# A change to a kernel

A Trainium2 kernel in raw Bass. Each change is traced through the code before it is run; then its result is given, and at the end why.

## The inputs

From the reference program:

~~~python
D_MODEL = 1024
BATCH = 1
SEQ = 256
DEPTH = 2
HEAD_DIM = 64
N_Q_HEADS = 8
N_KV_HEADS = 2
GQA_GROUP = N_Q_HEADS // N_KV_HEADS
ATTN_WIDTH = N_Q_HEADS * HEAD_DIM
KV_WIDTH = N_KV_HEADS * HEAD_DIM
WINDOW = 128
BLOCK = 128
CONV_WIDTH = D_MODEL - ATTN_WIDTH
CONV_KERNEL = 31
IN_PROJ_WIDTH = ATTN_WIDTH + 2 * KV_WIDTH + 2 * CONV_WIDTH
D_FF_DENSE = 2816
N_EXPERTS = 8
TOP_K = 2
D_FF_EXPERT = 3584
N_DENSE = (DEPTH + 1) // 2
N_MOE = DEPTH // 2
NORM_EPS = 1e-6
kernel_name = "hybrid_swa_sink_conformer_moe"
_drawn_inputs = setup_inputs
def setup_inputs(seed: int = 0) -> dict:
    key = jax.random.key(seed)
    ks = jax.random.split(key, 24)
    f32 = jnp.float32
    nrm = lambda k, shape, scale: jax.random.normal(k, shape, f32) * scale
    return {
        "x": nrm(ks[0], (BATCH, SEQ, D_MODEL), 1.0),
        "attn_norm_g": 1.0 + nrm(ks[1], (DEPTH, D_MODEL), 0.02),
        "w_in": nrm(ks[2], (DEPTH, D_MODEL, IN_PROJ_WIDTH), D_MODEL ** -0.5),
        "q_norm_g": 1.0 + nrm(ks[3], (DEPTH, HEAD_DIM), 0.02),
        "k_norm_g": 1.0 + nrm(ks[4], (DEPTH, HEAD_DIM), 0.02),
        "sinks": nrm(ks[5], (DEPTH, N_Q_HEADS), 0.5),
        "conv_w": nrm(ks[6], (DEPTH, CONV_KERNEL, CONV_WIDTH), CONV_KERNEL ** -0.5),
        "conv_b": nrm(ks[7], (DEPTH, CONV_WIDTH), 0.02),
        "conv_ln_g": 1.0 + nrm(ks[8], (DEPTH, CONV_WIDTH), 0.02),
        "conv_ln_b": nrm(ks[9], (DEPTH, CONV_WIDTH), 0.02),
        "w_out": nrm(ks[10], (DEPTH, D_MODEL, D_MODEL), D_MODEL ** -0.5),
        "ffn_norm_g": 1.0 + nrm(ks[11], (DEPTH, D_MODEL), 0.02),
        "dense_w_gate": nrm(ks[12], (N_DENSE, D_MODEL, D_FF_DENSE), D_MODEL ** -0.5),
        "dense_w_up": nrm(ks[13], (N_DENSE, D_MODEL, D_FF_DENSE), D_MODEL ** -0.5),
        "dense_w_down": nrm(ks[14], (N_DENSE, D_FF_DENSE, D_MODEL), D_FF_DENSE ** -0.5),
        "w_router": nrm(ks[15], (N_MOE, D_MODEL, N_EXPERTS), D_MODEL ** -0.5),
        "moe_w_gate": nrm(ks[16], (N_MOE, N_EXPERTS, D_MODEL, D_FF_EXPERT), D_MODEL ** -0.5),
        "moe_w_up": nrm(ks[17], (N_MOE, N_EXPERTS, D_MODEL, D_FF_EXPERT), D_MODEL ** -0.5),
        "moe_w_down": nrm(ks[18], (N_MOE, N_EXPERTS, D_FF_EXPERT, D_MODEL), D_FF_EXPERT ** -0.5),
    }
def setup_inputs(seed=0):
    import zlib
    import numpy as np
    out = dict(_drawn_inputs(seed))
    spreads = {}
    factors = {'q_norm_g': 3.058, 'k_norm_g': 5.324, 'sinks': 2.879}
    for name, (base, spread) in spreads.items():
        noise = np.random.default_rng([zlib.crc32(name.encode()), seed]).standard_normal(out[name].shape)
        drawn = base * np.exp(spread * noise) if base else spread * noise
        out[name] = __import__('jax').numpy.asarray(drawn.astype(out[name].dtype))
    for name, factor in factors.items():
        out[name] = (out[name] * factor).astype(out[name].dtype)
    return out
~~~

## The kernel

This version passes the check below. Parts that the changes do not touch are left out, as marked.

~~~python
from contextlib import ExitStack
import concourse.bass as bass
from concourse import mybir
F32 = mybir.dt.float32
F32R = mybir.dt.float32r
I32 = mybir.dt.int32
ALU = mybir.AluOpType
ACT = mybir.ActivationFunctionType
AX = mybir.AxisListType
P = 128
WINDOW = 128
RAW_RING = 6
# ... lines 13 to 15 left out
def hybrid_trunk(nc, x, attn_norm_g, w_in, q_norm_g, k_norm_g, sinks, conv_w, conv_b, conv_ln_g,
                 conv_ln_b, w_out, ffn_norm_g, dense_w_gate, dense_w_up, dense_w_down,
                 w_router, moe_w_gate, moe_w_up, moe_w_down, out):
    _, S, D = x.shape
    L, _, IN_W = w_in.shape
    HD = q_norm_g.shape[1]
    NH = sinks.shape[1]
    TAPS, CW = conv_w.shape[1], conv_w.shape[2]
    AW = NH * HD
    KVW = (IN_W - AW - 2 * CW) // 2
    NKV = KVW // HD
    DFF = dense_w_gate.shape[2]
    NE, EFF = moe_w_gate.shape[1], moe_w_gate.shape[3]
    NB = S // P
    KC = D // P
    CC = CW // P
    HP = NH // 2
    PAD = TAPS - 1
    QUAD = 32
# ... lines 35 to 42 stand in the diff
    DG = DFF // 256
    EG = EFF // 512
    S_FRONT = [0, FRONT_SLOTS + 3 * DG]
    S_DENSE = FRONT_SLOTS
# ... lines 47 to 52 left out
    with ExitStack() as ctx:
        def sb(name, shape, dt=F32):
            return ctx.enter_context(nc.sbuf_tensor(name, shape, dt))
        def sem(name):
            return ctx.enter_context(nc.semaphore(name))
        raw = sb("raw", [P, RAW_RING, SLOT])
# ... lines 59 to 67 stand in the diff
        v_sb = sb("v_sb", [P, NB, KVW])
        sc0 = sb("sc0", [P, NH, P + 1])
        work_a = sb("work_a", [P, 3072])
        work_b = sb("work_b", [P, NH * (2 * P + 1)])
# ... lines 72 to 75 left out
        mean_w = sb("mean_w", [P, P])
        tri = sb("tri", [P, P])
        pcol = sb("pcol", [P, 3, L, CC])
        taps = sb("taps", [P, L, TG, CC, 4])
        mask = sb("mask", [P, QUAD])
        qkg = sb("qkg", [P, 2, L])
        sink_b = sb("sink_b", [P, L, NH])
        eps_t = sb("eps_t", [P, 1])
# ... lines 84 to 91 left out
        wr = sb("wr", [P, KC, NE])
# ... lines 93 to 116 left out
        ps = ctx.enter_context(nc.psum_tensor("ps", [P, 8, 512], F32))
        MAX_OVER = (2 * S) // (P + 1)
        y_dram = nc.dram_tensor("y_slots", ((NE + MAX_OVER) * P, D), F32, kind="Internal").ap()
        zero_r = sb("zero_r", [P, P], F32R)
        CONST_LOADS = 16 * (3 + 4)
# ... lines 122 to 131 stand in the diff
        kdup = work_a[:, 512:1024].rearrange("p (b g r d) -> p b g r d", b=NB, g=NKV, r=2)
# ... lines 133 to 139 stand in the diff
        wconv = gnorm[:, :, :].rearrange("p h (i g m) -> p h i g m", i=TG, g=4)
        pT = work_a[:, :].rearrange("p (m h q) -> p m h q", m=3, h=NH)
        sc1 = work_b[:, :].rearrange("p (h s) -> p h s", h=NH)
        scores = [sc0[:, :, :], sc1]
        onehot = work_b[:, 0:NB * NE * P].rearrange("p (b e c) -> p b e c", b=NB, e=NE)
        hT_plain = work_a[:, 0:KC * S].rearrange("p (k t) -> p k t", k=KC)
        y_sb = work_a[:, 0:D]
        silu_t = work_a[:, 2048:2560]
        prod_t = work_a[:, 2560:3072]
        xg = [t.rearrange("p k (r c) -> p k r c", r=2) for t in hT]
        y_rows = raw[:, 0:4, 0:D]
# ... lines 151 to 161 left out
        w_used = sem("w_used")
# ... lines 163 to 168 left out
        rstd_done = sem("rstd_done")
        h_done = sem("h_done")
        h_turned = sem("h_turned")
        hT_high_done = sem("hT_high_done")
# ... lines 173 to 179 stand in the diff
        qk_sq_done = sem("qk_sq_done")
        v_done = sem("v_done")
        qk_ss_done = sem("qk_ss_done")
        qk_rms_done = sem("qk_rms_done")
# ... lines 184 to 188 left out
        max_done = sem("max_done")
# ... lines 190 to 196 left out
        cat_high_done = sem("cat_high_done")
        cat_low_done = sem("cat_low_done")
        ln_sum = sem("ln_sum")
        ln_step = sem("ln_step")
        ln_sq_done = sem("ln_sq_done")
        ln_sd_done = sem("ln_sd_done")
# ... lines 203 to 230 left out
        w_in_v = w_in.rearrange("l (k p) n -> l p k n", p=P)
# ... lines 232 to 240 left out
        VAL, GATE = AW + 2 * KVW, AW + 2 * KVW + CW
# ... lines 242 to 260 left out
        def _(sp):
            def load(s, src, k, i=None, per=0):
                if s >= RAW_RING:
                    sp.wait_ge(w_low_done, at(i, per, s - RAW_RING + 1))
                if i is not None:
                    sp.sem_inc(slot_claimed, 1)
                sp.dma_start(raw_slot(s, k), src).then_inc(landed[s % RAW_RING], 16)
            def front(l):
                b = S_FRONT[l]
                for j in range(2):
                    load(b + j, w_in_v[l, :, 4 * j:4 * j + 4, 0:512], 4)
# ... lines 272 to 287 stand in the diff
            def dense_down(s, row, i=None):
                load(s, dd_v[:, bass.ds(row, 2), :], 2, i, 6)
            def gate_up(s, e, g, i, per, half=(0, 1)):
                for n in half:
                    v = (eg_v, eu_v)[n]
                    for j in range(2):
                        load(s + 2 * n + j, v[e, :, 4 * j:4 * j + 4, 512 * g:512 * g + 512], 4, i, per)
            def down(s, e, g, i, per):
                for j in range(2):
                    load(s + j, ed_v[e, :, 4 * g + 2 * j:4 * g + 2 * j + 2, :], 2, i, per)
            def expert_steps(s, experts, following, i, per):
                groups = [(e, g) for e in experts for g in range(EG)]
                for n, (e, g) in enumerate(groups):
# ... lines 301 to 306 left out
            def constants():
                for r, v in enumerate((conv_b, conv_ln_g, conv_ln_b)):
                    sp.dma_start(vec_rows[L * CC * r:L * CC * (r + 1), :], v.rearrange("l (c p) -> (l c) p", p=P)).then_inc(consts_loaded, 16)
                for r in range(2):
                    for n, g in enumerate((q_norm_g, k_norm_g)):
                        sp.dma_start(vec_rows[VEC + n * L:VEC + (n + 1) * L, r * HD:(r + 1) * HD], g).then_inc(consts_loaded, 16)
                for l in range(L):
                    sp.dma_start(sink_b[:, l, :], bcast(sinks[l])).then_inc(sinks_loaded, 16)
                sp.dma_start(wr[:, :, :], w_router.rearrange("o (k p) e -> p (o k) e", p=P)).then_inc(sinks_loaded, 16)
            sp.dma_start(xr[:, 0, :], x_v[:, 0, :]).then_inc(x_loaded[0], 16)
# ... lines 317 to 324 stand in the diff
                    dense_down(S_DENSE + 4 + 3 * u, i * 4 + 2 * u, i)
            dense_down(S_DENSE + 3 * DG - 1, 2 * (DG - 1))
# ... lines 327 to 334 stand in the diff
                expert_steps(S_OVER + 4, (e,), None, m, OVER)
            with sp.Fori(0, NE // 2 - 1) as i:
                expert_steps(S_MOE + 4, (i * 2, i * 2 + 1), (i * 2 + 2, 0), i, PAIR)
            expert_steps(S_MOE + 4 + (NE // 2 - 1) * PAIR, (NE - 2, NE - 1), None, None, 0)
            overflow_passes(sp, passes_in_all(sp), one_pass)
            for t in range(NB):
                sp.wait_ge(combined, 2 * t + 2)
                sp.dma_start(out_v[:, t, :], xr[:, t, :]).then_inc(out_stored, 16)
            sp.wait_ge(out_stored, 16 * NB)
        @block.gpsimd
        def _(pool):
# ... lines 346 to 370 left out
            for l in range(L):
                for i in range(TG):
                    n = min(4, TAPS - 4 * i)
                    pool.dma_start(tap_rows[CG * i:CG * (i + 1), l, 0:QUAD * n].rearrange("g (j c) -> g j c", j=n),
                                   conv_w[l, 4 * i:4 * i + n, :].rearrange("j (g c) -> g j c", c=QUAD)).then_inc(taps_loaded, 16)
            def conv(l):
                pool.wait_ge(h_done, 4 * l + 2)
                pool.wait_ge(prm_ready, 4)
                for c in range(CC):
                    if c > 1:
                        pool.wait_ge(conv_done, CC * l + c - 1)
                    pool.tensor_tensor(wconv[:, c % 2], mask[:, :].unsqueeze(1).unsqueeze(1).to_broadcast([P, TG, 4, QUAD]),
                                       taps[:, l, :, c, :].unsqueeze(3).to_broadcast([P, TG, 4, QUAD]), ALU.mult).then_inc(wconv_built, 1)
                pool.wait_ge(conv_done, CC * (l + 1))
# ... lines 385 to 387 left out
            pool.memset(cacc[:, :, :], 0.0).then_inc(pool_consts, 1)
            pool.wait_ge(pool_consts, 13)
            for m in range(MAX_OVER):
                pool.dma_start(y_dram[(NE + m) * P:(NE + m + 1) * P, :], cacc[:, :, :].rearrange("p c t -> p (c t)")).then_inc(zeros_stored, 16)
# ... lines 392 to 411 left out
        def _(act):
            def high(s, i=None, per=0):
                act.wait_ge(landed[s % RAW_RING], at(i, per // RAW_RING * 16, 16 * (s // RAW_RING + 1)))
                if s >= PART_RING:
                    act.wait_ge(w_used, at(i, per, s - PART_RING + 1))
                act.activation(w_part[0][:, s % PART_RING, :], raw[:, s % RAW_RING, :], ACT.Copy).then_inc(w_high_done, 1)
            def norm(q, slots, split=True):
                for b in range(NB):
# ... lines 420 to 425 left out
                    act.activation(rms[:, q, b:b + 1], ss[:, q, b:b + 1], ACT.Sqrt, scale=1.0 / D, bias=eps_t[:, :]).then_inc(rms_done, 1)
                for j in range(KC // 2):
# ... lines 428 to 430 left out
                    src = ps[:, j, :].rearrange("p (k t) -> p k t", k=2)
                    if split:
                        act.activation(hT[0][:, 2 * j:2 * j + 2, :], src, ACT.Copy).then_inc(hT_high_done, 1)
                    else:
# ... lines 435 to 441 stand in the diff
                act.activation(warm[:, tables[0] - 1:tables[0]], eps_t[:, :], function)
            def front(l):
                b = S_FRONT[l]
# ... lines 445 to 450 left out
                act.wait_ge(w_used, b + 2)
                act.activation(q_sq, ps[:, 0:2, :], ACT.Square).then_inc(qk_sq_done, 1)
                high(b + 4)
                act.wait_ge(w_used, b + 3)
                kv = ps[:, 2, :].rearrange("p (b n) -> p b n", b=NB)
                act.activation(k_sq, kv[:, :, 0:KVW], ACT.Square).then_inc(qk_sq_done, 1)
                act.activation(v_sb[:, :, :], kv[:, :, KVW:2 * KVW], ACT.Copy).then_inc(v_done, 1)
# ... lines 458 to 472 stand in the diff
                    act.wait_ge(max_done, NB * l + t + 1)
                    for h in range(NH):
                        act.activation(scores[t][:, h, :], scores[t][:, h, :], ACT.Exp, bias=mx[:, t, h:h + 1],
# ... lines 476 to 486 stand in the diff
                conv_copy(l, 0)
# ... lines 488 to 503 stand in the diff
                for c in range(CC):
                    act.activation(cacc[:, c, :], cacc[:, c, :], ACT.Silu, scale=pcol[:, 1, l, c:c + 1],
                                   bias=pcol[:, 2, l, c:c + 1]).then_inc(silu_c, 1)
                    if c % 2:
                        act.wait_ge(silu_c, CC * l + c + 1)
                        act.activation(cat[0][:, CC + c - 1:CC + c + 1, :], cacc[:, c - 1:c + 1, :], ACT.Copy).then_inc(cat_high_done, 1)
                load_table(ACT.Sqrt)
            def gather_high(i, per, e):
                for j in range(2):
                    act.wait_ge(gathered, at(i, 2 * per, 2 * e + j + 1))
                    act.activation(xg[0][:, 4 * j:4 * j + 4, e % 2, :], ps[:, (3, 6)[j], :].rearrange("p (k c) -> p k c", k=4), ACT.Copy).then_inc(xg_high_done, 1)
            def expert_steps(s, n, e, experts, following, i, pers):
                per_s, per_n, per_e = pers
                for k in range(experts * EG):
# ... lines 518 to 522 left out
                    act.activation(act_part[0][:, k % 2, :], ps[:, 2, :], ACT.Copy).then_inc(act_high_done, 1)
                    if not last:
                        high(t + 3, i, per_s)
                        act.wait_ge(w_used, at(i, per_s, t + 2))
# ... lines 527 to 533 left out
                    if k % EG == EG - 1:
                        x_ = e + k // EG
                        act.wait_ge(w_used, at(i, per_s, t + (2 if last else 6)))
                        act.wait_ge(y_free, at(i, per_e, x_ + 1))
                        act.activation(y_sb, ps[:, 4:6, :].rearrange("p a n -> p (a n)"), ACT.Copy).then_inc(y_copied, 1)
# ... lines 539 to 545 left out
            act.wait_ge(w_used, b + 1)
# ... lines 547 to 549 left out
            act.activation(act_part[0][:, 0, :], prod_t, ACT.Copy).then_inc(act_high_done, 1)
            high(b + 4)
            with act.Fori(0, (DG - 1) // 2) as i:
                for u in range(2):
                    t = b + 2 + 3 * u
                    act.wait_ge(w_used, at(i, 6, t + 1))
# ... lines 556 to 559 left out
                    act.activation(act_part[0][:, 1 - u, :], prod_t, ACT.Copy).then_inc(act_high_done, 1)
# ... lines 561 to 570 left out
            act.wait_ge(w_used, S_MOE + 2)
# ... lines 572 to 577 left out
            def one_pass(e, m):
# ... lines 579 to 582 left out
                act.wait_ge(w_used, at(m, OVER, S_OVER + 2))
# ... lines 584 to 589 left out
        def _(dve):
# ... lines 591 to 595 left out
            def low(s, i=None, per=0):
                dve.wait_ge(w_high_done, at(i, per, s + 1))
                r, q = s % RAW_RING, s % PART_RING
                dve.tensor_tensor(w_part[1][:, q, :], raw[:, r, :], w_part[0][:, q, :], ALU.subtract).then_inc(w_low_done, 1)
            def norm(q, slots, split=True):
                if q > 0:
                    for b in range(NB):
                        if b == 0:
# ... lines 604 to 610 stand in the diff
                    link(dve.reciprocal(rstd[:, q, b:b + 1], rms[:, q, b:b + 1]))
                    dve.wait_ge(gain_loaded[q % 2], 16 * (q // 2 + 1))
                    dve.scalar_tensor_tensor(out=h_td[:, b, :], in0=xr[:, b, :], scalar=rstd[:, q, b:b + 1],
                                             in1=gnorm[:, q % 2, :], op0=ALU.mult, op1=ALU.mult).then_inc(h_done, 1)
                if split:
                    for j in range(KC // 2):
                        if q == 0 and j % 2 == 0:
                            low(slots[j // 2])
                        dve.wait_ge(hT_high_done, 4 * q + j + 1)
                        dve.tensor_tensor(hT[1][:, 2 * j:2 * j + 2, :], ps[:, j, :].rearrange("p (k t) -> p k t", k=2),
                                          hT[0][:, 2 * j:2 * j + 2, :], ALU.subtract).then_inc(hT_low_done, 1)
                if q > 0:
                    for slot in slots:
                        low(slot)
            def bias_and_max(l, t):
# ... lines 626 to 629 left out
                for h in range(NH):
                    m = head_place(h)
                    raw_s = ps[:, T1_BANK[m // per_bank] if t else 2 + m // per_bank, m % per_bank * n:(m % per_bank + 1) * n]
                    dve.scalar_tensor_tensor(out=scores[t][:, h, 0:n], in0=ndist[:, 2 * P - n:2 * P], scalar=2.0 ** (-8.0 * (h + 1) / NH),
                                             in1=raw_s, op0=ALU.mult, op1=ALU.add).then_inc(biased, 1)
# ... lines 635 to 637 left out
                dve.tensor_scalar(mx[:, t, :], mx[:, t, :], -1.0, None, ALU.mult).then_inc(max_done, 1)
            def normalise(l, t):
# ... lines 640 to 642 left out
                dve.tensor_tensor(scores[t][:, :, 0:n], scores[t][:, :, 0:n],
                                  pinv[:, t, :].unsqueeze(2).to_broadcast([P, NH, n]), ALU.mult).then_inc(probs_done, 1)
            def front(l):
                b = S_FRONT[l]
                if l == 0:
                    norm(0, (0, 1))
                    low(2)
                else:
                    norm(2, (b + 2,))
                low(b + 3)
                dve.wait_ge(qk_sq_done, 2 * l + 1)
                dve.tensor_reduce(qkss[:, 0:NB * NH], q_sq.rearrange("p b (h d) -> p (b h) d", d=HD), AX.X, ALU.add).then_inc(qk_ss_done, 1)
                low(b + 4)
                dve.wait_ge(qk_sq_done, 2 * l + 2)
                dve.tensor_reduce(qkss[:, NB * NH:], k_sq.rearrange("p b (h d) -> p (b h) d", d=HD), AX.X, ALU.add).then_inc(qk_ss_done, 1)
                dve.wait_ge(qk_rms_done, l + 1)
                link(dve.reciprocal(qkr[:, :], qkr[:, :]))
                kr = qkr[:, NB * NH:].rearrange("p (b g) -> p b g", b=NB).unsqueeze(3).to_broadcast([P, NB, NKV, HD])
                k_ps = ps[:, 2, :].rearrange("p (b m d) -> p b m d", b=NB, d=HD)[:, :, 0:NKV, :]
                for r in range(2):
                    dve.tensor_tensor(kdup[:, :, :, r, :], k_ps, kr, ALU.mult).then_inc(qk_ready, 1)
                q3 = q_n.rearrange("p b (h d) -> p (b h) d", d=HD)
                dve.tensor_tensor(q3, ps[:, 0:2, :].rearrange("p b (h d) -> p (b h) d", d=HD),
                                  qkr[:, 0:NB * NH].unsqueeze(2).to_broadcast([P, NB * NH, HD]), ALU.mult).then_inc(qk_ready, 1)
                if l == 0:
                    dve.wait_ge(prm_turned, 1)
                    dve.tensor_copy(taps[:, :, :, :, :].rearrange("p l i c g -> p (l i c g)"), ps[:, 3, 0:L * P]).then_inc(prm_ready, 1)
                    dve.tensor_copy(pcol[:, :, :, :].rearrange("p v l c -> p (v l c)"), ps[:, 3, L * P:L * P + VEC]).then_inc(prm_ready, 1)
# ... lines 671 to 694 stand in the diff
                low(b + 10)
                for c in range(0, CC, 2):
                    dve.wait_ge(cat_high_done, 4 * l + 3 + c // 2)
                    dve.tensor_tensor(cat[1][:, CC + c:CC + c + 2, :], cacc[:, c:c + 2, :], cat[0][:, CC + c:CC + c + 2, :], ALU.subtract).then_inc(cat_low_done, 1)
            def route():
                dve.wait_ge(routed, 1)
                link(dve.tensor_copy(lg[:, :, :], ps[:, 4, 0:NB * NE].rearrange("p (b e) -> p b e", b=NB)))
                mine = lg[:, :, :].unsqueeze(3).to_broadcast([P, NB, NE, NE])
                other = lg[:, :, :].unsqueeze(2).to_broadcast([P, NB, NE, NE])
                dve.tensor_tensor(cmp_a[:, :, :, :], other, mine, ALU.is_gt)
                link(dve.tensor_tensor(cmp_b[:, :, :, :], other, mine, ALU.is_equal))
                link(dve.tensor_tensor(cmp_b[:, :, :, :], cmp_b[:, :, :, :], tri8[:, :, :].unsqueeze(1).to_broadcast([P, NB, NE, NE]), ALU.mult))
# ... lines 707 to 712 left out
                for r in range(2):
                    link(dve.tensor_tensor(tmp8[:, r], selr[:, r], lg[:, :, :], ALU.mult))
                link(dve.tensor_reduce(top_l[:, :, :], tmp8[:, :, :, :], AX.X, ALU.add))
                dve.tensor_tensor(zt[:, :], top_l[:, 1], top_l[:, 0], ALU.subtract).then_inc(zdiff_done, 1)
                dve.wait_ge(counted, 1)
                link(dve.tensor_copy(pos[:, :, :], ps[:, 5, 0:NB * NE].rearrange("p (b e) -> p b e", b=NB)))
                link(dve.scalar_tensor_tensor(out=possel[:, :, :], in0=pos[:, :, :], scalar=1.0, in1=sel[:, :, :], op0=ALU.add, op1=ALU.mult))
                link(dve.tensor_scalar(possel[:, :, :], possel[:, :, :], -1.0, None, ALU.add))
                for e0, e1 in ((0, 1), (1, NE)):
                    for b in range(NB):
                        dve.tensor_tensor(onehot[:, b, e0:e1], iota_c[:, :].unsqueeze(1).to_broadcast([P, e1 - e0, P]),
                                          possel[:, b, e0:e1].unsqueeze(2).to_broadcast([P, e1 - e0, P]), ALU.is_equal).then_inc(onehot_done, 1)
            def place():
                link(dve.tensor_scalar(over_f[:, :], ps[:, 5, NB * NE:(NB + 1) * NE], float(P), None, ALU.is_gt))
                link(dve.tensor_copy(over_i[:, :], over_f[:, :]))
                link(dve.tensor_tensor(cmp_a[:, 0], tri8[:, :, :], over_f[:, :].unsqueeze(1).to_broadcast([P, NE, NE]), ALU.mult))
# ... lines 729 to 745 left out
            def gather_low(i, per, e):
                for j in range(2):
                    dve.wait_ge(xg_high_done, at(i, 2 * per, 2 * e + j + 1))
                    dst = xg[1][:, 4 * j:4 * j + 4, e % 2, :]
                    dve.tensor_tensor(dst, ps[:, (3, 6)[j], :].rearrange("p (k c) -> p k c", k=4),
                                      xg[0][:, 4 * j:4 * j + 4, e % 2, :], ALU.subtract).then_inc(xg_low_done, 1)
            def expert_steps(s, n, e, experts, following, i, pers):
                per_s, per_n, per_e = pers
                for k in range(experts * EG):
# ... lines 755 to 759 left out
                    dve.tensor_tensor(act_part[1][:, k % 2, :], ps[:, 2, :], act_part[0][:, k % 2, :], ALU.subtract).then_inc(act_low_done, 1)
# ... lines 761 to 767 left out
                    dve.wait_ge(w_used, at(i, per_s, t + 4))
                    dve.wait_ge(silu_done, at(i, per_n, DG + n + k + 2))
                    dve.tensor_tensor(prod_t, ps[:, 1, :], silu_t, ALU.mult).then_inc(prod_done, 1)
                    low(t + 6, i, per_s)
                    low(t + 7, i, per_s)
            dve.memset(eps_t[:, :], EPS).then_inc(dve_consts, 1)
            dve.memset(ones[:, :], 1.0).then_inc(dve_consts, 1)
            dve.memset(mean_w[:, :], 1.0 / CW).then_inc(dve_consts, 1)
            dve.memset(hpad[:, :, 0:PAD], 0.0).then_inc(dve_consts, 1)
            dve.memset(hpad[:, :, PAD + S:], 0.0).then_inc(dve_consts, 1)
            dve.memset(tap_rows[3 * QUAD:4 * QUAD, :, 3 * QUAD:4 * QUAD], 0.0).then_inc(dve_consts, 1)
            dve.memset(zero_r[:, :].bitcast(F32), 0.0).then_inc(dve_consts, 1)
            dve.wait_ge(ident_ready, 2)
            dve.tensor_reduce(mask[:, :], ident[:, :].rearrange("p (j c) -> p c j", c=QUAD), AX.X, ALU.add).then_inc(prm_ready, 1)
# ... lines 782 to 786 left out
            dve.wait_ge(w_used, b + 2)
            dve.wait_ge(silu_done, 1)
            dve.tensor_tensor(prod_t, ps[:, 1, :], silu_t, ALU.mult).then_inc(prod_done, 1)
            dve.wait_ge(act_high_done, 1)
            dve.tensor_tensor(act_part[1][:, 0, :], prod_t, act_part[0][:, 0, :], ALU.subtract).then_inc(act_low_done, 1)
            low(b + 4)
            with dve.Fori(0, (DG - 1) // 2) as i:
                for u in range(2):
                    t = b + 2 + 3 * u
                    low(t + 3, i, 6)
                    dve.wait_ge(w_used, at(i, 6, t + 2))
                    dve.wait_ge(silu_done, at(i, 2, u + 2))
                    dve.wait_ge(act_low_done, at(i, 2, u + 1))
                    dve.tensor_tensor(prod_t, ps[:, 2 * (1 - u) + 1, :], silu_t, ALU.mult).then_inc(prod_done, 1)
                    low(t + 4, i, 6)
                    dve.wait_ge(act_high_done, at(i, 2, u + 2))
                    dve.tensor_tensor(act_part[1][:, 1 - u, :], prod_t, act_part[0][:, 1 - u, :], ALU.subtract).then_inc(act_low_done, 1)
# ... lines 804 to 813 left out
            dve.wait_ge(w_used, S_MOE + 4)
            dve.wait_ge(silu_done, DG + 1)
            dve.tensor_tensor(prod_t, ps[:, 1, :], silu_t, ALU.mult).then_inc(prod_done, 1)
# ... lines 817 to 821 left out
            def one_pass(e, m):
                dve.tensor_scalar(pos[:, :, :], possel[:, :, :], -float(P), None, ALU.add).then_inc(shifted, 1)
                dve.wait_ge(shifted, m + 1)
                for b in range(NB):
                    dve.tensor_tensor(onehot[:, b], iota_c[:, :].unsqueeze(1).to_broadcast([P, NE, P]),
                                      pos[:, b, :].unsqueeze(2).to_broadcast([P, NE, P]), ALU.is_equal).then_inc(onehot_done, 1)
# ... lines 828 to 832 left out
                dve.wait_ge(w_used, at(m, OVER, S_OVER + 4))
                dve.wait_ge(silu_done, at(m, EG, DG + NE * EG + 1))
                dve.tensor_tensor(prod_t, ps[:, 1, :], silu_t, ALU.mult).then_inc(prod_done, 1)
# ... lines 836 to 838 left out
            for b in range(NB):
                for r in range(2):
# ... lines 841 to 843 left out
                    dve.scalar_tensor_tensor(out=xr[:, b, :], in0=y_rows[:, 2 * r + b, :], scalar=top_w[:, r, b:b + 1],
                                             in1=xr[:, b, :], op0=ALU.mult, op1=ALU.add).then_inc(combined, 1)
        @block.tensor
        def _(pe):
            def mm(out_, lhsT, rhs, start, stop=False):
                return pe.matmul(out_, lhsT, rhs, start=start, stop=stop, skip_group_check=True)
            def terms(out_, tokens, tidx, weights, widx, start, stop, weights_move=True):
                for n, (a, w) in enumerate(TERMS):
                    x_ = tokens[a][tidx]
                    w_ = weights[w][widx]
                    lhsT, rhs = (x_, w_) if weights_move else (w_, x_)
                    last = mm(out_, lhsT, rhs, start and n == 0, stop and n == 2)
                return last
            def slot(s, k, i=None, per=0):
                pe.wait_ge(w_low_done, at(i, per, s + 1))
                return [part_slot(0, s, k), part_slot(1, s, k)]
            def order(last_slot):
                return [(0, 0), (0, 1), (1, 0), (1, 1)] if last_slot else [(0, 0), (1, 0), (0, 1), (1, 1)]
            def norm_turn(q):
                for b in range(NB):
                    pe.wait_ge(h_done, 2 * q + b + 1)
                    for k in range(KC):
                        last = pe.transpose(ps[:, k // 2, (k % 2) * S + b * P:(k % 2) * S + (b + 1) * P],
# ... lines 867 to 869 left out
            def front(l):
                b = S_FRONT[l]
                norm_turn(2 * l)
                for j in range(2):
                    w = slot(b + j, 4)
                    pe.wait_ge(hT_low_done, 8 * l + 2 * j + 2)
                    for k in range(4):
                        for t in range(NB):
                            last = terms(ps[:, t, :], hT, (slice(None), 4 * j + k, slice(t * P, (t + 1) * P)), w, (slice(None), k, slice(None)),
                                         j == 0 and k == 0, j == 1 and k == 3)
                    last.then_inc(w_used, 1)
                w = slot(b + 2, 8)
                for k in range(8):
                    for t in range(NB):
                        last = terms(ps[:, 2, t * 2 * KVW:(t + 1) * 2 * KVW], hT, (slice(None), k, slice(t * P, (t + 1) * P)), w, (slice(None), k, slice(None)),
                                     k == 0 and t == 0, k == 7)
                last.then_inc(w_used, 1)
                if l == 0:
                    pe.wait_ge(consts_loaded, CONST_LOADS)
                    pe.wait_ge(taps_loaded, 16 * L * TG)
# ... lines 890 to 905 stand in the diff
                for t in range(NB):
                    for g in range(NKV):
                        last = pe.transpose(ps[:, 3, g * S + t * P:g * S + (t + 1) * P], kdup[:, t, g].rearrange("p r d -> p (r d)"), ident[:, :])
                last.then_inc(qk_turned, 1)
                pe.wait_ge(qk_ready, 3 * l + 3)
                for t in range(NB):
# ... lines 912 to 939 stand in the diff
                    last.then_inc(p_turned, 1)
                def attend(t):
                    pe.wait_ge(pT_done, 3 * l + (1, 3)[t])
# ... lines 943 to 980 stand in the diff
                project(2)
                pe.wait_ge(cat_low_done, 4 * l + 4)
                project(3)
            def dense_gate_up(s, u, i=None):
                for m in range(2):
                    w = slot(s + m, 8, i, 6)
                    for f in range(2):
                        for k in range(KC):
                            last = terms(ps[:, 2 * u + m, f * S:(f + 1) * S], hT, (slice(None), k, slice(None)), w, (slice(None), k, slice(f * P, (f + 1) * P)),
                                         f == 0 and k == 0, k == KC - 1, weights_move=False)
                    last.then_inc(w_used, 1)
            def dense_down(s, u, start, stop, i=None):
                w = slot(s, 2, i, 6)
                a = [t[:, u, :].rearrange("p (f t) -> p f t", f=2) for t in act_part]
                for t, f in order(stop):
                    for hf in range(2):
                        last = terms(ps[:, 4 + 2 * t + hf, :], a, (slice(None), f, slice(t * P, (t + 1) * P)), w, (slice(None), f, slice(hf * 512, (hf + 1) * 512)),
# ... lines 998 to 1000 left out
                last.then_inc(w_used, 1)
            def gather(i, per, e, e_reg):
                for j in range(2):
                    for k in range(4):
                        for b in range(NB):
                            last = mm(ps[:, (3, 6)[j], k * P:(k + 1) * P], h_td[:, b, (4 * j + k) * P:(4 * j + k + 1) * P],
                                      onehot[:, b, e_reg, :], k == 0 and b == 0, b == 1)
                    last.then_inc(gathered, 1)
            def gate_up(s, r, i, per):
                for m in range(2):
                    for j in range(2):
                        w = slot(s + 2 * m + j, 4, i, per)
                        for k in range(4):
                            last = terms(ps[:, m, :], xg, (slice(None), 4 * j + k, r, slice(None)), w, (slice(None), k, slice(None)),
                                         j == 0 and k == 0, j == 1 and k == 3)
                        last.then_inc(w_used, 1)
# ... lines 1017 to 1020 left out
            def expert_steps(s, n, e, experts, following, i, pers, e_reg):
                per_s, per_n, per_e = pers
                for k in range(experts * EG):
# ... lines 1024 to 1037 left out
                    for j in range(2):
# ... lines 1039 to 1044 left out
                        last.then_inc(w_used, 1)
# ... lines 1046 to 1078 left out
            mm(ps[:, 5, 2 * NE:3 * NE], ones[:, :], sel[:, 1, :], False, True).then_inc(counted, 1)
# ... lines 1080 to 1117 left out
~~~

## The check

Each version is built for the chip and then run in the instruction-level simulator with its race detector on. The run must end, and the outputs must be finite and agree with the reference within bounds. A version can fail by a data race, a semaphore race, a deadlock, NaN or inf, wrong values, a read of memory that it has not written, or a refusal by the build. The simulator fills memory that was never written with NaN and refuses most reads of bytes that still belong to an earlier tile.

## Change 1, to the kernel above

~~~diff
--- before.py
+++ after.py
@@ -35,8 +35,7 @@
     TG = (TAPS + 3) // 4
     CG = CW // QUAD
     REP = S + 4 * (TG - 1)
-    OUT_BANK = (0, 6)
-    T1_BANK = (0, 1, 6, 7)
+    T1_BANK = (0, 1, 4, 6)
     EPS = 1e-6
     assert NB == 2 and KC == 8 and CC == 4 and HD == 64 and NKV == 2 and NH == 8 and L == 2
     FRONT_SLOTS = 11
@@ -59,9 +58,9 @@
         w_part = [sb("w_high", [P, PART_RING, SLOT], F32R), sb("w_low", [P, PART_RING, SLOT], F32R)]
         xr = sb("xr", [P, NB, D])
         h_td = sb("h_td", [P, NB, D])
-        hT_both = sb("hT_both", [P, CG * REP], F32R)
+        hT_both = sb("hT_both", [P, 2 * KC * S], F32R)
         cat = [sb("cat_high", [P, KC, S], F32R), sb("cat_low", [P, KC, S], F32R)]
-        act_part = [sb("act_high", [P, 2, 512], F32R), sb("act_low", [P, 2, 512], F32R)]
+        act_both = sb("act_both", [P, CG // 2 * REP], F32R)
         gnorm = sb("gnorm", [P, 2, D])
         hpad = sb("hpad", [P, CC, PAD + S + 2])
         cacc = sb("cacc", [P, CC, S])
@@ -122,10 +121,10 @@
         DVE_CONSTS = 7
         GATHER_AT = 3
         h_flat = h_td[:, :, :].rearrange("p b d -> p (b d)")
-        sig = h_flat[:, 0:CC * S].rearrange("p (c t) -> p c t", c=CC)
+        sig = h_flat[:, D:D + CC * S].rearrange("p (c t) -> p c t", c=CC)
         q_n = h_flat[:, 0:NB * AW].rearrange("p (b n) -> p b n", b=NB)
         q_sq = h_flat[:, D:D + NB * AW].rearrange("p (b n) -> p b n", b=NB)
-        ln_sq = sig
+        ln_sq = h_flat[:, 0:CC * S].rearrange("p (c t) -> p c t", c=CC)
         ln_sd = h_flat[:, D:D + S]
         ln_r = h_flat[:, D + S:D + 2 * S]
         k_sq = work_a[:, 0:NB * KVW].rearrange("p (b n) -> p b n", b=NB)
@@ -133,7 +132,8 @@
         kT = work_a[:, 1024:1536].rearrange("p (g t) -> p g t", g=NKV)
         qT = work_a[:, 2048:3072].rearrange("p (j t) -> p j t", j=HP)
         hT = [hT_both[:, n * KC * S:(n + 1) * KC * S].rearrange("p (k t) -> p k t", k=KC) for n in range(2)]
-        hrep = hT_both[:, :].bitcast(F32).rearrange("p (c g s) -> p c g s", c=CC, g=4)
+        act_part = [act_both[:, n * 1024:(n + 1) * 1024].rearrange("p (u f) -> p u f", u=2) for n in range(2)]
+        hrep = [t[:, 0:CG // 2 * REP].bitcast(F32).rearrange("p (c g s) -> p c g s", c=2, g=4) for t in (act_both, hT_both)]
         tap_rows = work_b[:, 0:L * P].rearrange("n (l m) -> n l m", l=L)
         VEC = 3 * L * CC
         vec_rows = work_b[0:VEC + 2 * L, L * P:(L + 1) * P]
@@ -173,7 +173,7 @@
         hT_low_done = sem("hT_low_done")
         sig_done = sem("sig_done")
         glu_done = sem("glu_done")
-        replicated = sem("replicated")
+        replicated = [sem("replicated0"), sem("replicated1")]
         wconv_built = sem("wconv_built")
         conv_done = sem("conv_done")
         conv_copied = sem("conv_copied")
@@ -272,16 +272,17 @@
                 if l == 0:
                     constants()
                 load(b + 2, w_in_v[l, :, :, AW:AW + 2 * KVW], 8)
-                for n, col in enumerate((VAL, GATE)):
-                    for j in range(2):
-                        load(b + 3 + 2 * n + j, w_in_v[l, :, 4 * j:4 * j + 4, col:col + 512], 4)
+                for half in range(2):
+                    for n, col in enumerate((VAL, GATE)):
+                        load(b + 3 + 2 * half + n, w_in_v[l, :, :, col + half * CW // 2:col + (half + 1) * CW // 2], 8)
                 for j in range(4):
                     load(b + 7 + j, w_out_v[l, :, 2 * j:2 * j + 2, :], 2)
-            def replicate(l):
-                sp.wait_ge(glu_done, l + 1)
+            def replicate(l, half):
+                sp.wait_ge(glu_done, 2 * l + half + 1)
                 for j in range(4):
                     for g in range(4):
-                        sp.dma_start(hrep[QUAD * j:QUAD * (j + 1), :, g, :], hpad[QUAD * g:QUAD * (g + 1), :, j:j + REP]).then_inc(replicated, 16)
+                        sp.dma_start(hrep[half][QUAD * j:QUAD * (j + 1), :, g, :],
+                                     hpad[QUAD * g:QUAD * (g + 1), 2 * half:2 * half + 2, j:j + REP]).then_inc(replicated[half], 16)
             def dense_gate_up(s, col, i=None):
                 load(s, dg_v[:, :, bass.ds(col, 256)], 8, i, 6)
                 load(s + 1, du_v[:, :, bass.ds(col, 256)], 8, i, 6)
@@ -317,8 +318,9 @@
             sp.dma_start(gnorm[:, 0, :], bcast(attn_norm_g[0])).then_inc(gain_loaded[0], 16)
             sp.dma_start(xr[:, 1, :], x_v[:, 1, :]).then_inc(x_loaded[1], 16)
             front(0)
+            replicate(0, 0)
             dense_gate_up(S_DENSE, 0)
-            replicate(0)
+            replicate(0, 1)
             with sp.Fori(0, (DG - 1) // 2) as i:
                 for u in range(2):
                     dense_gate_up(S_DENSE + 2 + 3 * u, i * 512 + 256 * (u + 1), i)
@@ -327,8 +329,9 @@
             sp.wait_ge(h_done, 4)
             sp.dma_start(gnorm[:, 0, :], bcast(attn_norm_g[1])).then_inc(gain_loaded[0], 16)
             front(1)
+            replicate(1, 0)
             gate_up(S_MOE, 0, 0, None, 0, (0,))
-            replicate(1)
+            replicate(1, 1)
             gate_up(S_MOE, 0, 0, None, 0, (1,))
             def one_pass(e, m):
                 gate_up(S_OVER, e, 0, m, OVER)
@@ -435,7 +438,7 @@
                         act.activation(hT_plain[:, 2 * j:2 * j + 2, :], src, ACT.Copy).then_inc(hT_plain_done, 1)
             def conv_copy(l, c):
                 act.wait_ge(conv_done, CC * l + c // 2 * 2 + 2)
-                act.activation(cacc[:, c, :], ps[:, 4 + c // 2, c % 2 * S:(c % 2 + 1) * S], ACT.Identity, bias=pcol[:, 0, l, c:c + 1]).then_inc(conv_copied, 1)
+                act.activation(cacc[:, c, :], ps[:, 2 + c // 2, c % 2 * S:(c % 2 + 1) * S], ACT.Identity, bias=pcol[:, 0, l, c:c + 1]).then_inc(conv_copied, 1)
             tables = [0]
             def load_table(function):
                 tables[0] += 1
@@ -458,15 +461,18 @@
                 act.wait_ge(qk_ss_done, 2 * l + 2)
                 act.activation(qkr[:, :], qkss[:, :], ACT.Sqrt, scale=1.0 / HD, bias=eps_t[:, :]).then_inc(qk_rms_done, 1)
                 high(b + 5)
+                load_table(ACT.Sigmoid)
+                def gate(half):
+                    act.wait_ge(w_used, b + 5 + 2 * half)
+                    act.activation(sig[:, 2 * half:2 * half + 2, :], ps[:, 6 + half, :].rearrange("p (c t) -> p c t", c=2), ACT.Sigmoid).then_inc(sig_done, 1)
+                gate(0)
                 high(b + 6)
-                load_table(ACT.Sigmoid)
                 act.wait_ge(qk_turned, 2 * l + 1)
                 act.activation(kT[:, :, :], ps[:, 3, :].rearrange("p (g t) -> p g t", g=NKV), ACT.Copy, scale=qkg[:, 1, l:l + 1]).then_inc(qkT_done, 1)
                 act.wait_ge(qk_turned, 2 * l + 2)
                 act.activation(qT[:, :, :], ps[:, 0:2, :].rearrange("p a (j t) -> p (a j) t", j=2), ACT.Copy, scale=qkg[:, 0, l:l + 1]).then_inc(qkT_done, 1)
                 high(b + 7)
-                act.wait_ge(w_used, b + 7)
-                act.activation(sig, ps[:, 6:8, :].rearrange("p a (c t) -> p (a c) t", c=2), ACT.Sigmoid).then_inc(sig_done, 1)
+                gate(1)
                 load_table(ACT.Exp)
                 high(b + 8)
                 for t in range(NB):
@@ -476,11 +482,11 @@
                                        accum_out=psums[:, t, h:h + 1]).then_inc(exp_done, 1)
                 def turn_copied(m):
                     act.wait_ge(p_turned, 3 * l + m + 1)
-                    bank = (2, 0, 6)[m]
+                    bank = (0, 4, 6)[m]
                     act.activation(pT[:, m, :, :], ps[:, bank:bank + 2, :].rearrange("p a (h q) -> p (a h) q", h=4), ACT.Copy).then_inc(pT_done, 1)
                 def attended(t):
                     act.wait_ge(pv_done, NB * l + t + 1)
-                    act.activation(cat[0][:, 0:HP, t * P:(t + 1) * P], ps[:, 2 + t, :].rearrange("p (j q) -> p j q", j=HP), ACT.Copy).then_inc(cat_high_done, 1)
+                    act.activation(cat[0][:, 0:HP, t * P:(t + 1) * P], ps[:, t, :].rearrange("p (j q) -> p j q", j=HP), ACT.Copy).then_inc(cat_high_done, 1)
                 if l:
                     act.wait_ge(zeros_stored, 16 * MAX_OVER)
                 turn_copied(0)
@@ -488,16 +494,16 @@
                 conv_copy(l, 1)
                 attended(0)
                 high(b + 9)
+                turn_copied(1)
+                turn_copied(2)
                 conv_copy(l, 2)
                 conv_copy(l, 3)
-                turn_copied(1)
-                turn_copied(2)
                 attended(1)
                 load_table(ACT.Sqrt)
                 act.wait_ge(ln_step, 2 * l + 1)
                 act.activation(ln_sq, cacc[:, :, :], ACT.Square).then_inc(ln_sq_done, 1)
                 act.wait_ge(ln_sum, 2 * l + 2)
-                act.activation(ln_sd, ps[:, 5, 0:S], ACT.Sqrt, bias=eps_t[:, :]).then_inc(ln_sd_done, 1)
+                act.activation(ln_sd, ps[:, 3, 0:S], ACT.Sqrt, bias=eps_t[:, :]).then_inc(ln_sd_done, 1)
                 high(b + 10)
                 load_table(ACT.Silu)
                 act.wait_ge(ln_step, 2 * l + 2)
@@ -604,7 +610,7 @@
                             dve.wait_ge(block0_projected, q)
                         else:
                             dve.wait_ge(w_used, (S_DENSE, S_FRONT[1], S_MOE)[q - 1])
-                        bank = OUT_BANK[b] if q % 2 else 4 + 2 * b
+                        bank = 4 + 2 * b
                         dve.tensor_tensor(xr[:, b, :], xr[:, b, :], ps[:, bank:bank + 2, :].rearrange("p a n -> p (a n)"), ALU.add).then_inc(x_added, 1)
                 for b in range(NB):
                     dve.wait_ge(rms_done, 2 * q + b + 1)
@@ -671,24 +677,28 @@
                     dve.tensor_scalar(qkg[:, 0, :], ps[:, 3, L * P + VEC:L * P + VEC + L], HD ** -0.5, None, ALU.mult).then_inc(prm_ready, 1)
                     dve.tensor_copy(qkg[:, 1, :], ps[:, 3, L * P + VEC + L:L * P + VEC + 2 * L]).then_inc(prm_ready, 1)
                 low(b + 5)
+                def glu(half):
+                    dve.wait_ge(sig_done, 2 * l + half + 1)
+                    dve.tensor_tensor(hpad[:, 2 * half:2 * half + 2, PAD:PAD + S], ps[:, 4 + half, :].rearrange("p (c t) -> p c t", c=2),
+                                      sig[:, 2 * half:2 * half + 2, :], ALU.mult).then_inc(glu_done, 1)
+                glu(0)
                 low(b + 6)
-                low(b + 7)
-                dve.wait_ge(sig_done, l + 1)
-                dve.tensor_tensor(hpad[:, :, PAD:PAD + S], ps[:, 4:6, :].rearrange("p a (c t) -> p (a c) t", c=2), sig, ALU.mult).then_inc(glu_done, 1)
                 if l == 0:
                     dve.wait_ge(sinks_loaded, 16 * 3)
                 bias_and_max(l, 0)
                 bias_and_max(l, 1)
+                low(b + 7)
+                glu(1)
                 normalise(l, 0)
                 low(b + 8)
                 normalise(l, 1)
                 low(b + 9)
                 for t in range(NB):
                     dve.wait_ge(cat_high_done, 4 * l + t + 1)
-                    dve.tensor_tensor(cat[1][:, 0:HP, t * P:(t + 1) * P], ps[:, 2 + t, :].rearrange("p (j q) -> p j q", j=HP),
+                    dve.tensor_tensor(cat[1][:, 0:HP, t * P:(t + 1) * P], ps[:, t, :].rearrange("p (j q) -> p j q", j=HP),
                                       cat[0][:, 0:HP, t * P:(t + 1) * P], ALU.subtract).then_inc(cat_low_done, 1)
                 dve.wait_ge(ln_sum, 2 * l + 1)
-                dve.tensor_tensor(cacc[:, :, :], cacc[:, :, :], ps[:, 4, 0:S].unsqueeze(1).to_broadcast([P, CC, S]), ALU.subtract).then_inc(ln_step, 1)
+                dve.tensor_tensor(cacc[:, :, :], cacc[:, :, :], ps[:, 2, 0:S].unsqueeze(1).to_broadcast([P, CC, S]), ALU.subtract).then_inc(ln_step, 1)
                 dve.wait_ge(ln_sd_done, l + 1)
                 link(dve.reciprocal(ln_r, ln_sd))
                 dve.tensor_tensor(cacc[:, :, :], cacc[:, :, :], ln_r.unsqueeze(1).to_broadcast([P, CC, S]), ALU.mult).then_inc(ln_step, 1)
@@ -890,16 +900,16 @@
                     for m in range(L):
                         pe.transpose(ps[:, 3, m * P:(m + 1) * P], tap_rows[:, m, :], ident[:, :])
                     pe.transpose(ps[:, 3, L * P:L * P + VEC + 2 * L], vec_rows, ident[0:VEC + 2 * L, 0:VEC + 2 * L]).then_inc(prm_turned, 1)
-                def channels(m):
-                    for j in range(2):
-                        w = slot(b + 3 + 2 * m + j, 4)
-                        for c in range(CC):
-                            o = ps[:, 4 + 2 * m + c // 2, (c % 2) * S:(c % 2 + 1) * S]
-                            for k in range(4):
-                                last = terms(o, hT, (slice(None), 4 * j + k, slice(None)), w, (slice(None), k, slice(c * P, (c + 1) * P)),
-                                             j == 0 and k == 0 and c % 2 == 0, j == 1 and k == 3, weights_move=False)
-                        last.then_inc(w_used, 1)
-                channels(0)
+                def channels(half, m):
+                    w = slot(b + 3 + 2 * half + m, 8)
+                    for c in range(2):
+                        o = ps[:, 4 + 2 * m + half, c * S:(c + 1) * S]
+                        for k in range(KC):
+                            last = terms(o, hT, (slice(None), k, slice(None)), w, (slice(None), k, slice(c * P, (c + 1) * P)),
+                                         k == 0 and c == 0, k == KC - 1, weights_move=False)
+                    last.then_inc(w_used, 1)
+                channels(0, 0)
+                channels(0, 1)
                 if l == 0:
                     pe.wait_ge(prm_ready, 5)
                 pe.wait_ge(qk_ready, 3 * l + 2)
@@ -912,28 +922,31 @@
                     for j in range(HP):
                         last = pe.transpose(ps[:, j // 2, (j % 2) * S + t * P:(j % 2) * S + (t + 1) * P], q_n[:, t, j * P:(j + 1) * P], ident[:, :])
                 last.then_inc(qk_turned, 1)
-                channels(1)
+                channels(1, 0)
                 pe.wait_ge(qkT_done, 2 * l + 2)
                 pe.wait_ge(v_done, l + 1)
                 for t in range(NB):
                     n = P * (t + 1)
                     per_bank = 512 // n
                     if t:
-                        pe.wait_ge(sig_done, l + 1)
+                        pe.wait_ge(glu_done, 2 * l + 1)
                     for h in range(NH):
                         r, m = h % 2, head_place(h)
                         o = ps[:, T1_BANK[m // per_bank] if t else 2 + m // per_bank, (m % per_bank) * n:(m % per_bank + 1) * n]
                         last = mm(o, qT[r * HD:(r + 1) * HD, h // 2, t * P:(t + 1) * P], kT[r * HD:(r + 1) * HD, h // (NH // NKV), 0:n], True, True)
                     last.then_inc(scored, 1)
+                channels(1, 1)
                 def conv_chunk(c):
+                    if c % 2 == 0:
+                        pe.wait_ge(replicated[c // 2], 16 * 16 * (l + 1))
                     pe.wait_ge(wconv_built, CC * l + c + 1)
                     for i in range(TG):
                         for g in range(4):
-                            last = mm(ps[QUAD * g:QUAD * (g + 1), 4 + c // 2, c % 2 * S:(c % 2 + 1) * S], wconv[:, c % 2, i, g, :],
-                                      hrep[:, c, g, 4 * i:4 * i + S], i == 0, i == TG - 1)
+                            last = mm(ps[QUAD * g:QUAD * (g + 1), 2 + c // 2, c % 2 * S:(c % 2 + 1) * S], wconv[:, c % 2, i, g, :],
+                                      hrep[c // 2][:, c % 2, g, 4 * i:4 * i + S], i == 0, i == TG - 1)
                     last.then_inc(conv_done, 1)
                 def turn_probs(m):
-                    t, kb, bank = ((0, 0, 2), (1, 0, 0), (1, 1, 6))[m]
+                    t, kb, bank = ((0, 0, 0), (1, 0, 4), (1, 1, 6))[m]
                     pe.wait_ge(probs_done, NB * l + t + 1)
                     for h in range(NH):
                         last = pe.transpose(ps[:, bank + h // 4, (h % 4) * P:(h % 4 + 1) * P], scores[t][:, h, kb * P:(kb + 1) * P], ident[:, :])
@@ -943,38 +956,38 @@
                     for g in range(NKV):
                         for r in range(2):
                             h0 = g * (NH // NKV) + r
-                            o = ps[r * HD:(r + 1) * HD, 2 + t, 2 * g * P:(2 * g + 2) * P]
+                            o = ps[r * HD:(r + 1) * HD, t, 2 * g * P:(2 * g + 2) * P]
                             for kb in range(t + 1):
                                 last = mm(o, v_sb[:, kb, g * HD:(g + 1) * HD], pT[:, t + kb, h0:h0 + 3:2, :], kb == 0, kb == t)
                     last.then_inc(pv_done, 1)
-                pe.wait_ge(replicated, 16 * 16 * (l + 1))
+                pe.wait_ge(max_done, NB * l + 1)
                 conv_chunk(0)
                 conv_chunk(1)
                 turn_probs(0)
                 conv_chunk(2)
                 attend(0)
-                conv_chunk(3)
                 turn_probs(1)
                 turn_probs(2)
+                conv_chunk(3)
+                attend(1)
                 def project(j):
                     w = slot(b + 7 + j, 2)
                     for t, k in order(j == 3):
                         for hf in range(2):
-                            last = terms(ps[:, OUT_BANK[t] + hf, :], cat, (slice(None), 2 * j + k, slice(t * P, (t + 1) * P)), w, (slice(None), k, slice(hf * 512, (hf + 1) * 512)),
+                            last = terms(ps[:, 4 + 2 * t + hf, :], cat, (slice(None), 2 * j + k, slice(t * P, (t + 1) * P)), w, (slice(None), k, slice(hf * 512, (hf + 1) * 512)),
                                          j == 0 and k == 0, j == 3 and k == 1)
                         if j == 3 and (t, k) == (0, 1):
                             last.then_inc(block0_projected, 1)
                     last.then_inc(w_used, 1)
                 pe.wait_ge(conv_copied, CC * (l + 1))
                 for c in range(CC):
-                    last = mm(ps[:, 4, 0:S], mean_w[:, :], cacc[:, c, :], c == 0, c == CC - 1)
+                    last = mm(ps[:, 2, 0:S], mean_w[:, :], cacc[:, c, :], c == 0, c == CC - 1)
                 last.then_inc(ln_sum, 1)
-                attend(1)
                 pe.wait_ge(cat_low_done, 4 * l + 2)
                 project(0)
                 pe.wait_ge(ln_sq_done, l + 1)
                 for c in range(CC):
-                    last = mm(ps[:, 5, 0:S], mean_w[:, :], ln_sq[:, c, :], c == 0, c == CC - 1)
+                    last = mm(ps[:, 3, 0:S], mean_w[:, :], ln_sq[:, c, :], c == 0, c == CC - 1)
                 last.then_inc(ln_sum, 1)
                 project(1)
                 pe.wait_ge(cat_low_done, 4 * l + 3)
~~~

### Trace

1. Hunks in order.
- Constants: `OUT_BANK` goes; `T1_BANK` becomes (0,1,4,6).
- Buffers: `hT_both` becomes 4096 words per partition, and `act_both` (2272 words) replaces two 1024-word tensors.
- Views: `sig` moves to h_flat 1024:2048 and `ln_sq` stays at 0:1024. `act_part` and two `hrep` halves are new views.
- Semaphores: `replicated` is now a pair.
- SP: the value/gate loads are split by channel half, and `replicate` runs per half.
- ACT: `gate(half)` is added, conv copies read banks 2-3, turned banks are (0,4,6), attended banks 0-1, and the deviation is in bank 3.
- DVE: `bank = 4 + 2 * b`, `glu(half)`, cat low parts from banks 0-1, mean from bank 2.
- PE: `channels(half, m)`, conv in banks 2-3, a `max_done` wait, attend(1) earlier, projection in 4-7.

2. Sizes. TG=8, CG=16, REP=256+28=284. One half holds 2*4*284=2272 words, which fits `act_both` exactly and lies inside the 4096 of `hT_both`. `act_part` takes 0:1024 and 1024:2048. The hT views take 2*8*256=4096. The total shrinks: 4544+2048=6592 before, 6368 now. hpad rows are 30+256+2=288 long and the last read is j=3, 3:287. Source and destination of each copy are both [32,2,284]. Names and shapes resolve.

3. Do the weights match their new use? For half 1 the load takes `col + half * CW // 2` = col+256, width 256, all 8 k chunks: 2048 words, the same slot shape as `load(b + 2, ..., 8)`. Slots are b+3 (value 0), b+4 (gate 0), b+5 (value 1), b+6 (gate 1), and PE takes `b + 3 + 2 * half + m`. Banks `4 + 2 * m + half` give 4, 6, 5, 7 in that order. gate reads 6+half and glu reads 4+half. The first chunk's start clears the bank's bits; chunk c=1 carries no start, finds clear bits and overwrites, as the Trainium skill's PSUM page states. Values are right. conv chunk c reads `hrep[c // 2][:, c % 2]`, channel 2*half+c%2, which is correct.

4. Counts. w_used stands at b+3 after slot b+2, then b+4, b+5 after channels(0,*), b+6 after (1,0) and b+7 after (1,1). `gate` waits b+5, then b+7. sig_done is 2l+1, 2l+2 and glu_done likewise; SP waits `2 * l + half + 1`. Each half has 16 DMAs of 16, so 256 and then 512, matching `16 * 16 * (l + 1)`. Only full totals are awaited, so the DMA page's warning about intermediate counts does not bite.

5. Is `sig` laid over live bytes? It shares 1024:2048 with `q_sq`. ACT has already waited `qk_ss_done, 2 * l + 2`, so the reduce has finished. `q_n` (0:1024) is untouched by sig, which matters because gate(0) now runs before q_n is turned. ln_sq overwrites q_n only after qk_turned 2l+2. ln_sd and ln_r cover 1024:1536, the half read by glu(0). ACT writes ln_sd after ln_sum 2l+2, and PE had already waited `glu_done`. Clean.

6. hrep[1] overwrites hT. Can a channel matmul still be reading it? channels(1,1) is the last reader; its w_used b+7 leads to gate(1), sig_done, glu(1), glu_done 2l+2, then SP. The chain holds. hrep[0] overwrites act_part. In layer 1 the dense readers ended before norm 2's final w_used, which precedes h_done, the channels and glu(0). Later act_part writes follow w_used counts beyond the conv matmuls, and TensorE matmuls complete in program order.

7. hpad: layer 1's glu(0) writes rows that layer 0's DMA reads. Those DMAs were awaited by PE through replicated[0], and PE's signals carry it to DVE. glu(1) writes chunks 2:4 while the half-0 DMAs read 0:2, so they are disjoint.

8. PSUM, scores. t=0 goes to banks 2,3 after v_done and qkT_done (kT copied from 3, V from 2; DVE's k reads are covered by qk_ready). t=1 goes to 0, 1, 4, 6. Banks 0,1 were emptied by the qT copy. Bank 4 needs glu(0) and bank 6 needs gate(0); `pe.wait_ge(glu_done, 2 * l + 1)` covers both. Bank 5 still holds value half 1, and channels(1,1) writes bank 7; neither is a score bank. `head_place` is left out, but four distinct banks keep whatever separation of row tiles it gave.

9. conv_chunk(0) writes bank 2, last read by bias_and_max(l,0). `pe.wait_ge(max_done, NB * l + 1)` comes after that tile's maximum and covers bank 3 as well. conv_copy waits for both chunks of a bank, so ACT never reads a bank that PE writes.

10. turn_probs(0) now lands in banks 0,1, where t=1 scores were. It waits only probs_done 2l+1. Is bias_and_max(l,1) finished? DVE issues it before normalise(l,0), and its max negation depends on the reduction over those biased scores. The internal waits (lines 635-637) are left out, but the reduction needs the biased results complete. The order is therefore carried by the later normalise. attend(0) writes bank 0 after `pT_done` 3l+1, so both banks have been copied. attend(1) writes bank 1 while ACT or DVE may read bank 0: different banks.

11. turn_probs(1) takes 4,5: glu(1)'s read of 5 ended before replicated[1], awaited in conv_chunk(2). turn_probs(2) takes 6,7: gate(1)'s read of 7 precedes glu(1). project writes 4-7 after attend(1)'s wait on pT_done 3l+3. Mean goes to bank 2 and variance to bank 3 after `conv_copied, CC * (l + 1)`. norm reads `4 + 2 * b`: block 0 in 4,5 while PE finishes 6,7, since order(True) does t=0 first. norm_turn then writes 0-3, whose attention and layer-norm readers fed the projection.

12. Hang check. PE needs low(b+5) for channels(1,0): issued before glu(0). glu(0) needs gate(0), which needs slots b+3, b+4 only. low(b+6) follows glu(0) and high(b+6) follows gate(0). channels(1,1) then runs after the scores and needs nothing from bias_and_max. ACT issues high(b+7) before gate(1), so low(b+7) is met before glu(1). SP in replicate(0,0) holds only slots b+11 onward, and front's last load (b+10) needs low(b+4). The next loads need low(b+5), low(b+6), both ahead of glu(1).

13. PART_RING is left out. high(b+9) keeps its place before turn_copied(1), which the passing PE order allows only for at least three parts. With three it waits w_used b+7, given by channels(1,1). high(b+8) waits b+6, high(b+7) waits b+5. turn_copied(1), (2) now precede conv_copy 2, 3, and PE issues turn 1, turn 2, conv 3, attend 1 in the same sense. Pool's wconv for c=3 waits conv_done 4l+2, met early. No cycle appears.

14. Tables: Sigmoid is loaded before gate(0), and only Copy runs before gate(1). The Trainium skill says copy is in every set.

15. Weighing. No fault was found. The riskiest new access is turn_probs(0) into banks 0 and 1, ordered by probs_done behind the DVE's t=1 maximum. Remaining doubt lies in unprinted waits on renumbered semaphores and unprinted uses of banks 4-5. The forecast is a pass.

Verdict before the run: it passes the check (chance of passing: 86 in 100).

### Result

The version passed the check.

## Why change 1 passed

A near version failed with a semaphore race:

~~~text
SemaphoreRace: SP (I-103) increments semaphore 132:replicated from 256 to 272 and is not ordered after PE (I-4977)'s wait for it >= 256, which can be met by SP (I-82) (incremented it to 16), SP (I-83) (incremented it to 32), SP (I-84) (incremented it to 48), SP (I-85) (incremented it to 64), SP (I-86) (incremented it to 80), SP (I-87) (incremented it to 96), SP (I-88) (incremented it to 112), SP (I-89) (incremented it to 128), SP (I-90) (incremented it to 144), SP (I-91) (incremented it to 160), SP (I-92) (incremented it to 176), SP (I-93) (incremented it to 192), SP (I-94) (incremented it to 208), SP (I-95) (incremented it to 224), SP (I-96) (incremented it to 240), SP (I-97) (incremented i [cut]
~~~

From that version to this one:

~~~diff
--- before.py
+++ after.py
@@ -174,5 +174,5 @@
         sig_done = sem("sig_done")
         glu_done = sem("glu_done")
-        replicated = sem("replicated")
+        replicated = [sem("replicated0"), sem("replicated1")]
         wconv_built = sem("wconv_built")
         conv_done = sem("conv_done")
@@ -283,5 +283,5 @@
                     for g in range(4):
                         sp.dma_start(hrep[half][QUAD * j:QUAD * (j + 1), :, g, :],
-                                     hpad[QUAD * g:QUAD * (g + 1), 2 * half:2 * half + 2, j:j + REP]).then_inc(replicated, 16)
+                                     hpad[QUAD * g:QUAD * (g + 1), 2 * half:2 * half + 2, j:j + REP]).then_inc(replicated[half], 16)
             def dense_gate_up(s, col, i=None):
                 load(s, dg_v[:, :, bass.ds(col, 256)], 8, i, 6)
@@ -939,5 +939,5 @@
                 def conv_chunk(c):
                     if c % 2 == 0:
-                        pe.wait_ge(replicated, 16 * 16 * (2 * l + c // 2 + 1))
+                        pe.wait_ge(replicated[c // 2], 16 * 16 * (l + 1))
                     pe.wait_ge(wconv_built, CC * l + c + 1)
                     for i in range(TG):
~~~

The place most easily broken is PE's wait for the first half of the replicated convolution input. SP issues `replicate(l, 0)` and later `replicate(l, 1)` without waiting for the first batch to land. Each batch is 4 × 4 = 16 DMAs adding 16, or 256.

The near version counted both batches on one semaphore and waited `16 * 16 * (2 * l + c // 2 + 1)`, which is 256 for l = 0, c = 0. Its message says I-103 raises `replicated` from 256 to 272 unordered after PE's wait for 256. I-103 is likely the first DMA of half 1. Its increments could stand in for a late one of half 0, and PE would read `hrep[0]` before it is complete. The deciding rule is in the message, and the Trainium skill's DMA page gives the same hazard for DMAs in flight that share a semaphore.

Here `replicated[half]` keeps the batches apart, and `pe.wait_ge(replicated[c // 2], 16 * 16 * (l + 1))` needs all 256 increments of its own half. Layer 1's increments on the same semaphore come after `glu_done` of layer 1, which depends on PE's channel matmuls, issued after PE's layer 0 waits. That orders reuse across layers.

The pass covers the simulator only; a chip was not run.

The trace in hindsight. The forecast was right. Step 4 came closest to the deciding point: 16 DMAs of 16 per half, 256 then 512. That each half has its own semaphore is noted in step 1, and no step gives it as the reason. Its closing reason, "Only full totals are awaited", is too thin, since the near version's 256 was also a batch total; what matters is that no other batch in flight can add to that count. Step 7 supplies the ordering across layers. Step 15 ranked a PSUM access as riskiest and passed over this semaphore.

Steps 8, 10 and 13 leaned on the left-out `head_place`, the waits inside `bias_and_max` and `PART_RING`; the pass settles these for the simulator, along with step 15's doubt about unprinted waits and bank uses.

To carry over. When one batch of DMAs is split into two that may be in flight together, check whether the second batch's increments can meet the wait meant for the first; a threshold equal to the first batch's total does not prevent it, while a semaphore per batch does, provided its next reuse is ordered after the wait or after the increments that the wait counted.
